# A change to a kernel

A Trainium2 kernel in raw Bass. Each change is traced through the code before it is run; then its result is given, and at the end why.

## The inputs

From the reference program:

~~~python
D_MODEL = 1024
BATCH = 1
SEQ = 256
DEPTH = 2
CTX_LEN = 256
GRID_W = 64
N_MOD = 6
CONV_DIM = 512
CONV_K = 31
MLA_HEADS = 8
Q_LORA = 384
KV_LORA = 256
QK_NOPE = 64
QK_ROPE = 32
V_HEAD = 64
QK_HEAD = QK_NOPE + QK_ROPE
AXIS_PAIRS = QK_ROPE // 4
ROPE_THETA = 10000.0
SOFTMAX_SCALE = 1.0 / math.sqrt(QK_HEAD)
Q_BLOCK = 128
GMLP_DIM = 512
GMLP_GROUPS = 8
GMLP_GROUP_DIM = GMLP_DIM // GMLP_GROUPS
CHUNK = 128
N_BRANCH = 3
COL_Q = 2 * CONV_DIM
COL_KV = COL_Q + Q_LORA
COL_KR = COL_KV + KV_LORA
COL_GM = COL_KR + QK_ROPE
COL_GATE = COL_GM + 2 * GMLP_DIM
IN_DIM = COL_GATE + N_BRANCH * D_MODEL
D_FF = 2816
N_EXPERTS = 8
TOP_K = 2
D_FF_EXPERT = 3584
MOE_BLOCK = 128
N_DENSE_LAYERS = (DEPTH + 1) // 2
N_MOE_LAYERS = DEPTH // 2
RMS_EPS = 1e-6
LN_EPS = 1e-5
kernel_name = "hybrid_conv_mla_gmlp_moe_dit"
~~~

The reference program's inputs, by name, type and shape:

~~~text
x: float32 [1, 256, 1024]
c: float32 [1, 1024]
ctx: float32 [1, 256, 1024]
c_ctx: float32 [1024]
w_mod: float32 [2, 1024, 6144]
b_mod: float32 [2, 6144]
norm_g: float32 [2, 4, 1024]
w_in: float32 [2, 1024, 5792]
b_gate: float32 [2, 3072]
conv_dw: float32 [2, 31, 512]
conv_db: float32 [2, 512]
conv_ln_g: float32 [2, 512]
conv_ln_b: float32 [2, 512]
w_conv_out: float32 [2, 512, 1024]
q_norm_g: float32 [2, 384]
w_uq: float32 [2, 384, 768]
kv_norm_g: float32 [2, 256]
w_ukv: float32 [2, 256, 1024]
w_attn_out: float32 [2, 512, 1024]
gmlp_ln_g: float32 [2, 512]
gmlp_ln_b: float32 [2, 512]
w_spatial: float32 [2, 8, 128, 128]
b_spatial: float32 [2, 8, 128]
w_gmlp_out: float32 [2, 512, 1024]
w_out: float32 [2, 1024, 1024]
ffn_w13: float32 [1, 1024, 5632]
ffn_w2: float32 [1, 2816, 1024]
router_w: float32 [1, 1024, 8]
moe_w13: float32 [1, 8, 1024, 7168]
moe_w2: float32 [1, 8, 3584, 1024]
~~~

## The kernel

This version passes the check below. Parts that the changes do not touch are left out, as marked.

~~~python
from contextlib import ExitStack
import numpy as np
import concourse.bass as bass
from concourse import mybir
F32 = mybir.dt.float32
F32R = mybir.dt.float32r
I32 = mybir.dt.int32
U32 = mybir.dt.uint32
ACT = mybir.ActivationFunctionType
ALU = mybir.AluOpType
AX = mybir.AxisListType
P = 128
D = 1024
KD = D // P
LAT = 256
# ... lines 16 to 28 left out
EXPERTS = 8
FFE = 3584
SLOTS = 128
# ... lines 32 to 39 left out
SCALE = QK_HEAD ** -0.5
# ... lines 41 to 50 left out
NB = 7
HN = FFE // NB
KQ = HN // P
STEPS = []
for _q in range(1, NB + 1):
# ... lines 56 to 61 left out
    STEPS += [("w2", _q - 1, 0), ("w2", _q - 1, 1)]
STEPS.insert(STEPS.index(("a", NB - 1, 0)), ("gather", 0, 0))
def parts_of(kind):
# ... lines 65 to 70 stand in the diff
ECH = KD // 2 * HN
EN = 6 * NB
EN_LAST = len(LAST_CHUNKS)
ERAW = 6
ESPLIT = 6
BLOCKS_MIN, BLOCKS_MAX = 4, 11
BLOCKS = BLOCKS_MAX + 1
RC = 468
VECS = 6
# ... lines 80 to 86 left out
MOD_COL = 256
# ... lines 88 to 136 left out
SQ_ALL = 2 * (KD + 5 + 4 + 4 + KD + KD) + KD
# ... lines 138 to 145 left out
def build(nc, A, out):
    with ExitStack() as ctx:
        at = [16512]
        def place(name, shape, dt, where=None):
            size = 4 * int(np.prod(shape[1:]))
            if where is None:
                where = at[0]
                at[0] += (size + 31) // 32 * 32
            return nc.alloc_sbuf_tensor_at(name, shape, dt, offset=where)
        def sem(name):
            return ctx.enter_context(nc.semaphore(name))
        hres = place("hres", [P, KD, TOK], F32)
        par = [place(f"par{L}", [P, NPAR], F32) for L in range(LAYERS)]
        ident = place("ident", [P, P], F32)
        ones = place("ones", [P, P], F32)
        rope = place("rope", [P, LAT], F32)
# ... lines 162 to 164 left out
        eps = place("eps", [P, 2], F32)
        rstd = place("rstd", [P, TOK], F32)
        rdiag = rstd[:, 0:2 * P].rearrange("p (t q) -> p t q", t=2)
# ... lines 168 to 174 stand in the diff
        negmax = place("negmax", [P, 2], F32)
        rsum = place("rsum", [P, 2], F32)
        rinv = place("rinv", [P, 4], F32)
        rowmax = place("rowmax", [P, 2], F32)
        moe_base = at[0]
        cst = place("cst", [P, KD, 32], F32)
        cs32 = place("cs32", [P, KD, 2], F32, at[0] + 1024)
        modrow = [place(f"modrow{i}", [P, 256], F32) for i in range(2)]
        base = at[0]
# ... lines 184 to 197 left out
        at[0] = gm0
# ... lines 199 to 244 left out
        fT = place("fT", [P, KD, LAT], F32, ring_c[3])
        at[0] = ring_a[4] + 4 * ECH
        rc = place("rc", [P, RC], F32)
        hTl = place("hTl", [P, KQ, SLOTS], F32R, ring_a[4] + 4 * ECH)
        at[0] = ring_a[4] + 4 * ECH + 4 * HN
        rw = place("rw", [P, KD, EXPERTS], F32)
        rrp = place("rrp", [P, 2, BLOCKS], F32)
        wtp = place("wtp", [P, 2, BLOCKS + 1], F32)
        ids_f = place("ids_f", [P, BLOCKS], F32)
        ids_i = place("ids_i", [P, BLOCKS], I32)
        niter_i = place("niter_i", [P, 2], I32)
        assert at[0] <= ah_at, (at[0], ah_at)
        U = rc[:, 0:128]
        tri = rc[:, 128:400].rearrange("p (b c) -> p b c", b=17)
        eid16, thr16, roff16 = rc[:, 400:416], rc[:, 416:432], rc[:, 432:448]
# ... lines 260 to 268 stand in the diff
        prod17 = place("prod17", [P, 17, 16], F32, at[0] - 4 * 2 * BLOCKS * 16)
        top = place("top", [P, 2, 8], F32)
        topi = place("topi", [P, 2, 8], U32)
        topf = place("topf", [P, 2, 8], F32)
        oh1 = place("oh1", [P, 2, 8], F32)
        oh2 = place("oh2", [P, 2, 8], F32)
# ... lines 275 to 278 left out
        wt8 = place("wt8", [P, 2, 8], F32)
        wt16 = place("wt16", [P, 2, 2, 8], F32)
        valid = place("valid", [P, 2, 8], F32)
        bsel = place("bsel", [P, 16], F32)
        before = place("before", [P, 17], F32)
        assert at[0] <= r0 + 2 * 4 * HN, (at[0], r0)
# ... lines 285 to 291 stand in the diff
        S = place("S", [P, 2, SLOTS], F32, wsT_at)
# ... lines 293 to 299 stand in the diff
        acc_bank = ps[0:2]
        STAT, MISC = ps[2], ps[3]
        sc_bank = ps[4:6]
# ... lines 303 to 308 stand in the diff
        xt_landed = sem("xt_landed")
        layer_landed = sem("layer_landed")
# ... lines 311 to 327 left out
        sq_ready = sem("sq_ready")
# ... lines 329 to 359 left out
        e_lo = sem("e_lo")
        e_used = sem("e_used")
# ... lines 362 to 369 stand in the diff
        rank_psum = sem("rank_psum")
        niter_ready = sem("niter_ready")
# ... lines 372 to 380 left out
        hT_hi = sem("hT_hi")
        hT_lo = sem("hT_lo")
        y_hi = sem("y_hi")
        y_lo = sem("y_lo")
        sct_psum = sem("sct_psum")
# ... lines 386 to 391 stand in the diff
            return par[L][:, c:c + n]
        def streams(n):
            return [(0, LAT, 0)] + ([(LAT, TOK, 1)] if n == TOK else [])
        def live(L):
            return TOK if L < LAYERS - 1 else LAT
        def mod_bank(v):
            return (STAT if v in MOD_ATT[0] + MOD_ATT[1] else sc_bank[v % 2])[:, 0:256]
# ... lines 399 to 424 left out
        def _(sp):
# ... lines 426 to 440 left out
            for c in range(total):
# ... lines 442 to 448 left out
                if c == RAW - 1:
                    sp.dma_start(ident[:], A["ident"]).then_inc(const_landed, 16)
# ... lines 451 to 460 left out
            sp.dma_start(rw[:], A["rw"]).then_inc(const_landed, 16)
# ... lines 462 to 468 left out
            with sp.Fori(0, n_last) as it:
                this = sp.value_load(ids_i[0:1, bass.ds(it, 1)], min_val=0, max_val=EXPERTS - 1)
                following = sp.value_load(ids_i[0:1, bass.ds(it + 1, 1)], min_val=0, max_val=EXPERTS - 1)
                for c in range(EN):
                    sp.wait_ge(e_lo, it * EN + (EPRE + c + 1))
# ... lines 474 to 477 left out
            for m in range(ERAW, EN_LAST):
                sp.wait_ge(e_lo, n_last * EN + (EPRE + m - ERAW + 1))
                fetch(A["moe"][bass.ds(this, 1)], stored(ECHUNKS.index(LAST_CHUNKS[m])), EPRE + m)
            sp.wait_ge(e_lo, n_last * EN + (EPRE + EN_LAST))
            for half in range(2):
                sp.wait_ge(fin_ready, KD // 2 * (half + 1))
                ks = slice(KD // 2 * half, KD // 2 * (half + 1))
                sp.dma_start(out[:, ks, :], hres[:, ks, 0:LAT]).then_inc(out_landed, 16)
            sp.wait_ge(out_landed, 32)
        @block.gpsimd
        def _(pool):
# ... lines 489 to 501 left out
            for i in range(MOD_ATT_1 * KD, LAYERS * VECS * KD):
                pool.wait_ge(mod_used, max(i - MOD_A + 1, MOD_ATT_1 * KD))
# ... lines 504 to 511 stand in the diff
            def mm3(dst, wh, wl, xh, xl, first, last):
                pe.matmul(dst, wh, xh, start=first, stop=False, skip_group_check=True)
                pe.matmul(dst, wh, xl, start=False, stop=False, skip_group_check=True)
                return pe.matmul(dst, wl, xh, start=False, stop=last, skip_group_check=True)
# ... lines 516 to 524 left out
            def column_tile(key, xh, xl, nk, ntok, off=0, acc=None, wait_x=None, signal=chunk_used):
                wh, wl = weights(key)
                b = bank(acc or key)
                for k in range(nk):
                    if wait_x is not None:
                        pe.wait_ge(x_lo, wait_x[k])
                    cols = slice(off + k * P, off + (k + 1) * P)
# ... lines 532 to 534 left out
            def column_pair(keys, xh, xl, wait_x, ntok):
                ws = [weights(key) for key in keys]
                bs = [bank(key) for key in keys]
                for k in range(KD):
                    pe.wait_ge(x_lo, wait_x[k])
                    cols = slice(k * P, (k + 1) * P)
# ... lines 541 to 561 left out
            def sum_squares(nk, src, ntok, quarters=False):
                stat_bank()
                if quarters:
                    for k in range(nk):
                        pe.wait_ge(sq_ready, n.next(sq_ready))
# ... lines 567 to 570 left out
                for k in range(nk):
                    pe.wait_ge(sq_ready, n.next(sq_ready))
# ... lines 573 to 605 left out
            for L in range(LAYERS):
# ... lines 607 to 618 left out
                else:
# ... lines 620 to 624 left out
                    for k in range(KD):
                        pe.wait_ge(sq_ready, n.next(sq_ready))
# ... lines 627 to 658 left out
                wh, wl = weights(("uk", L))
                for j in range(4):
                    b = bank(("uk", L, j))
                    for k in range(2):
                        cols = slice(k * 512 + j * P, k * 512 + (j + 1) * P)
# ... lines 664 to 666 left out
                def queries(j):
                    wh, wl = weights(("uq", L, j))
                    for hh_ in range(2):
                        b = bank(("uq", L, j, hh_))
                        for k in range(3):
                            cols = slice((k * 2 + hh_) * P, (k * 2 + hh_ + 1) * P)
# ... lines 673 to 686 left out
                def turn(u):
# ... lines 688 to 716 left out
                wh, wl = weights(("uv", L))
# ... lines 718 to 792 left out
                for f in range(8):
# ... lines 794 to 796 left out
                    if f >= 1:
                        pe.wait_ge(sq_ready, n.next(sq_ready))
                        add_squares(ysq[:, (f - 1) % 2, 0:nq], nq, f == 1, False).then_inc(ysq_used, 1)
                pe.wait_ge(sq_ready, n.next(sq_ready))
                add_squares(ysq[:, 1, 0:nq], nq, False, True).then_inc(sumsq_psum, 1)
                n.next(sumsq_psum)
                if L == 0:
# ... lines 804 to 808 left out
                    for k in range(KD):
                        pe.wait_ge(sq_ready, n.next(sq_ready))
# ... lines 811 to 822 left out
                if L == 0:
# ... lines 824 to 826 left out
                    for g, ng in enumerate(FF_GROUPS):
# ... lines 828 to 839 left out
                        for f in range(8):
# ... lines 841 to 843 left out
                            if g == 2 and f >= 1:
                                pe.wait_ge(sq_ready, n.next(sq_ready))
                                add_squares(fh[:, (f - 1) % 2, :], TOK, f == 1, False).then_inc(ysq_used, 1)
                        k0 += ng
                    pe.wait_ge(sq_ready, n.next(sq_ready))
                    add_squares(fh[:, 1, :], TOK, False, True).then_inc(sumsq_psum, 1)
                    n.next(sumsq_psum)
# ... lines 851 to 859 stand in the diff
                        k = 4 * half + i
# ... lines 861 to 872 stand in the diff
            pe.matmul(STAT[:, 8:16], ones[:], mask[:, 0, :], start=True, stop=False, skip_group_check=True)
            pe.matmul(STAT[:, 8:16], U[:], mask[:, 1, :], start=False, stop=True, skip_group_check=True)
            pe.matmul(STAT[:, 16:24], ones[:], mask[:, 0, :], start=True, stop=False, skip_group_check=True)
            pe.matmul(STAT[:, 16:24], ones[:], mask[:, 1, :], start=False, stop=True,
                      skip_group_check=True).then_inc(rank_psum, 1)
# ... lines 878 to 886 left out
            def product13(which, it, c, count):
                if count is not None:
                    pe.wait_ge((silu_done, h_done)[which], count)
                for k in range(KD):
                    if k % 4 == 0:
                        pe.wait_ge(e_lo, it * EN + (c + k // 4 + 1))
                    wh, wl = ehi[(c + k // 4) % ESPLIT], elo[(c + k // 4) % ESPLIT]
                    cols = slice(k % 4 * HN, (k % 4 + 1) * HN)
# ... lines 895 to 907 left out
            product13(1, 0, 2, None)
            pe.wait_ge(niter_ready, 1)
# ... lines 910 to 918 stand in the diff
                    cols = slice(half * 512, half * 512 + 512)
                    pe.matmul(b[:], STr[:, t, :], yh[:, cols], start=True, stop=False, skip_group_check=True)
                    pe.matmul(b[:], STr[:, t, :], yl[:, cols], start=False, stop=True,
                              skip_group_check=True).then_inc(sct_psum, 1)
            def iteration(it, steps):
                c = EPRE
                for kind, q, half in steps:
# ... lines 926 to 929 left out
                    elif kind == "gather":
                        pe.wait_ge(s_ready, it + 2)
                        pe.wait_ge(sct_done, it * 4 + 4)
                        gather()
                    elif kind == "turn":
                        pe.wait_ge(h_done, it * NB + (q + 1))
                        for i in range(KQ):
                            mm = pe.transpose(ps[4][:, i * P:(i + 1) * P], hq[:, i * P:(i + 1) * P], ident[:])
                        mm.then_inc(hT_psum, 1)
                    elif kind == "w2":
                        if half == 0:
                            pe.wait_ge(hT_lo, it * NB + (q + 1))
                        elif q == 0:
# ... lines 943 to 951 stand in the diff
                        if (kind, q) == ("a", NB):
                            pe.wait_ge(xg_lo, it * 2 + 4)
                        product13(("a", "g").index(kind), it, c, it * NB + q)
# ... lines 955 to 961 left out
            for pair in range(4):
                for i in range(2):
                    k = 2 * pair + i
                    for t in range(2):
                        mm = pe.matmul(ps[4 + pair][:, i * LAT + t * P:i * LAT + (t + 1) * P],
                                       macc[:, t, k * P:(k + 1) * P], rdiag[:, t, :], start=True, stop=True,
                                       skip_group_check=True)
                mm.then_inc(mt_psum, 1)
        @block.scalar
        def _(act):
            n = Counts()
            hi_done = [0]
            def round_to(c_last):
                while hi_done[0] <= min(c_last, len(CHUNK) - 1):
# ... lines 976 to 979 left out
                    nc.scalar.copy(whi[c % SPLIT][:], raw[c % RAW][:]).then_inc(w_hi, 1)
                    hi_done[0] += 1
            def chain(ins):
                ins.then_inc(act_chain, 1)
                act.wait_ge(act_chain, n.next(act_chain))
# ... lines 985 to 997 left out
            def root(ntok, inv_n, which):
                act.wait_ge(sumsq_psum, n.next(sumsq_psum))
                nc.scalar.activation(std[:, 0:ntok], STAT[:, 0:ntok], ACT.Sqrt, bias=eps[:, which:which + 1],
                                     scale=inv_n).then_inc(std_ready, 1)
            def affine_hi(which, ntok, dst, chunks_at=()):
                for k in range(KD):
                    if k in chunks_at:
                        round_to(hi_done[0])
                    for lo, hi, s in streams(ntok):
                        act.wait_ge(norm_t, n.next(norm_t))
                        nc.scalar.activation(dst[:, k, lo:hi], t16[:, k, lo:hi], ACT.Identity,
                                             bias=modT[:, s, 24 * which + k:24 * which + k + 1]).then_inc(x_hi, 1)
            def pre_squares(of_residual):
                for k in range(KD):
                    if of_residual:
                        act.wait_ge(res_ready, n.next(res_ready))
                    nc.scalar.activation(t16[:, k, :], hres[:, k, :], ACT.Square).then_inc(sq_ready, 1)
            def round_e(it, c):
                act.wait_ge(raw_e[c % ERAW], (it * (EN // ERAW) + (c // ERAW + 1)) * 16)
                if not (isinstance(it, int) and c < ESPLIT):
                    act.wait_ge(e_used, it * EN + (c - ESPLIT + 1))
                nc.scalar.copy(ehi[c % ESPLIT][:], eraw[c % ERAW][:]).then_inc(e_hi, 1)
            def copy_rows(v):
# ... lines 1021 to 1023 left out
                nc.scalar.copy(modrow[v % 2][:], mod_bank(v)).then_inc(mod_rows, 1)
# ... lines 1025 to 1027 left out
            for L in range(LAYERS):
# ... lines 1029 to 1044 left out
                def low_rank(t, name, ntok):
                    b, free = await_acc((name, L))
                    nc.scalar.copy(c32[:, t, 0:ntok], b[:, 0:ntok]).then_inc(free, 1)
                    act.wait_ge(free, ACC[(name, L)] // 2 + 1)
                    nc.scalar.activation(sq5[:, t, 0:ntok], c32[:, t, 0:ntok], ACT.Square).then_inc(sq_ready, 1)
# ... lines 1050 to 1064 left out
                nc.scalar.copy(krt[64:96, 0, LAT:TOK], b[64:96, LAT:TOK]).then_inc(sig_ready, 1)
                for t in range(3):
                    low_rank(2 + t, f"q{t}", nq)
                def low_norm(tiles, ntok, g_name):
                    for t in tiles:
                        act.wait_ge(norm_t, n.next(norm_t))
                        nc.scalar.copy(cnh[:, t, 0:ntok], sq5[:, t, 0:ntok]).then_inc(x_hi, 1)
# ... lines 1072 to 1091 left out
                def take_queries(j):
                    for hh_ in range(2):
# ... lines 1094 to 1097 left out
                        nc.scalar.copy(qT_of(j)[0:64, hh_, 0:nq], b[0:64, 0:nq]).then_inc(sig_ready, 1)
                taken(act, ("ca", L, 3))
                take_queries(0)
                for t in range(4):
                    key = ("uv", L, t)
                    b, free = await_part(key, ("uv", L)) if t < 3 else await_acc(key, ("uv", L))
                    nc.scalar.copy(V[:, t, :], b[:]).then_inc(free, 1)
                for s in range(len(units) + 4):
                    if s and s % KD == 0 and s // KD <= len(MOD_ATT[L]):
                        copy_rows(MOD_ATT[L][s // KD - 1])
                    if 2 <= s <= len(units) + 1:
# ... lines 1109 to 1113 left out
                        nc.scalar.copy(pT[:, u % 2, 0:hi - lo], TB[:, 0:hi - lo]).then_inc(pt_ready, 1)
                    if s < len(units):
# ... lines 1116 to 1119 left out
                        nc.scalar.activation(pr[:, s % 2, 0:hi - lo], sc_bank[s % 2][:, 0:hi - lo], ACT.Exp,
                                             bias=negmax[:, s % 2:s % 2 + 1], scale=SCALE,
                                             accum_out=rsum[:, s % 2:s % 2 + 1]).then_inc(exp_ready, 1)
# ... lines 1123 to 1125 left out
                    if 3 <= s <= len(units) + 2:
# ... lines 1127 to 1130 left out
                        nc.scalar.activation(otok[:, t, 64 * h:64 * h + 64], o_bank[u % 2][:, 0:VH], ACT.Copy,
                                             scale=rinv[:, u % 4:u % 4 + 1]).then_inc(o_ready, 1)
                    if out_j is not None:
                        b = acc_bank[ACC[("ot", L, out_j)] % 2]
                        nc.scalar.copy(oh[:, out_j, 0:nq], b[:, 0:nq]).then_inc(x_hi, 1)
# ... lines 1136 to 1140 left out
                for i in range(4):
                    b, free = await_acc(("gu", L, i))
                    nc.scalar.activation(uT[:, i, 0:nq], b[:, 0:nq], ACT.Gelu_apprx_tanh).then_inc(free, 1)
                    if i == 0:
                        for k in range(4):
                            act.wait_ge(sub_ready, n.next(sub_ready))
                            nc.scalar.activation(sq4[:, k, 0:nq], vT[:, k, 0:nq], ACT.Square).then_inc(sq_ready, 1)
                    if i == 1:
                        root(nq, 1.0 / CONV, 1)
                    if i == 2:
                        for k in range(4):
                            act.wait_ge(norm_t, n.next(norm_t))
                            nc.scalar.activation(vT[:, k, 0:nq], vT[:, k, 0:nq], ACT.Identity,
                                                 bias=p_(L, "gmlp_ln_b", k),
                                                 scale=p_(L, "gmlp_ln_g", k)).then_inc(vt_ready, 1)
                round_to(CHUNK[("gu", L, 3)] + 2)
                for c in range(nq // P):
                    act.wait_ge(vt_psum, n.next(vt_psum))
                    nc.scalar.copy(vtok[:, c, :], TB[:]).then_inc(vtok_ready, 1)
                for i in range(4):
                    act.wait_ge(sub_ready, n.next(sub_ready))
                    nc.scalar.activation(sq4[:, i, 0:nq], cacc[:, i, 0:nq], ACT.Square).then_inc(sq_ready, 1)
                for i in range(4):
                    act.wait_ge(sp_done, 4 * L + i + 1)
                    nc.scalar.copy(gmh[:, i, 0:nq], uT[:, i, 0:nq]).then_inc(x_hi, 1)
                for f in range(8):
                    for b_ in range(3):
                        b, free = await_acc(("gate", L, f, b_))
                        nc.scalar.activation(gsig[:, b_, 0:nq], b[:, 0:nq], ACT.Sigmoid,
                                             bias=p_(L, "b_gate", 8 * b_ + f)).then_inc(free, 1)
                        if (f, b_) == (0, 0):
                            root(nq, 1.0 / CONV, 1)
                        if (f, b_) == (0, 1):
                            for i in range(4):
                                act.wait_ge(norm_t, n.next(norm_t))
                                nc.scalar.activation(vT[:, i, 0:nq], cacc[:, i, 0:nq], ACT.Silu,
                                                     bias=p_(L, "conv_ln_b", i),
                                                     scale=p_(L, "conv_ln_g", i)).then_inc(vt_ready, 1)
                                act.wait_ge(vt_ready, 8 * L + 4 + i + 1)
                                nc.scalar.copy(uch[:, i, 0:nq], vT[:, i, 0:nq]).then_inc(x_hi, 1)
                    round_to(CHUNK[("brg", L, f)] + 2)
                    act.wait_ge(norm_t, n.next(norm_t))
                    nc.scalar.copy(mh[:, f, 0:nq], msum[:, f % 2, 0:nq]).then_inc(x_hi, 1)
                for f in range(8):
                    b, free = await_acc(("out", L, f))
                    nc.scalar.copy(y16[:, f, 0:nq], b[:, 0:nq]).then_inc(free, 1)
# ... lines 1187 to 1189 left out
                    nc.scalar.activation(ysq[:, f % 2, 0:nq], y16[:, f, 0:nq], ACT.Square).then_inc(sq_ready, 1)
# ... lines 1191 to 1194 left out
                for k in range(KD):
                    act.wait_ge(res_ready, n.next(res_ready))
                    nc.scalar.activation(t16[:, k, 0:nq], hres[:, k, 0:nq], ACT.Square).then_inc(sq_ready, 1)
                root_quarters(nq)
                if L == 0:
# ... lines 1200 to 1203 left out
                    for g, ng in enumerate(FF_GROUPS):
                        for i in range(ng):
# ... lines 1206 to 1212 left out
                            nc.scalar.copy(hh[:, i, :], fh[:, k % 2, :]).then_inc(x_hi, 1)
                            if k == KD:
                                copy_rows(MOD_GAP + 2)
                        for f in range(8):
                            b, free = await_acc(("f2", g, f))
                            if g == 2:
# ... lines 1219 to 1221 left out
                                nc.scalar.activation(fh[:, f % 2, :], y16[:, f, :], ACT.Square).then_inc(sq_ready, 1)
# ... lines 1223 to 1225 left out
            round_e(0, 1)
            for k in range(KD):
# ... lines 1228 to 1235 stand in the diff
                    nc.scalar.copy(ftok(t, 4 * half, 4), ps[4 + 2 * t + half][:].rearrange("p (k f) -> p k f", k=4)
                                   ).then_inc(ft_ready, 1)
            def copy_gathered(k):
                for half in range(2):
                    act.wait_ge(g_psum, k + (half + 1))
                    nc.scalar.copy(xgh[:, 4 * half:4 * half + 4, :],
                                   ps[6 + half][:].rearrange("p (k s) -> p k s", k=4)).then_inc(xg_hi, 1)
            def copy_slots(k):
                act.wait_ge(st_psum, k)
                nc.scalar.copy(STr[:], MISC[:, 0:2 * P].rearrange("p (t s) -> p t s", t=2)).then_inc(st_ready, 1)
            def silu(it, c, count):
# ... lines 1247 to 1249 left out
                nc.scalar.activation(sact[:], acc_bank[0][:, 0:HN], ACT.Silu).then_inc(silu_done, 1)
# ... lines 1251 to 1262 left out
            n_iter = act.value_load(niter_i[0:1, 0:1], min_val=BLOCKS_MIN, max_val=BLOCKS_MAX)
            n_last = act.value_load(niter_i[0:1, 1:2], min_val=BLOCKS_MIN - 1, max_val=BLOCKS_MAX - 1)
            def round_next(it, c, steps):
                if steps is STEPS or c < EPRE + EN_LAST:
                    round_e(it, c)
            def iteration(it, steps):
                c = EPRE
                for kind, q, half in steps:
                    if (kind, half) == ("scatter", 1):
# ... lines 1272 to 1278 stand in the diff
                            act.wait_ge(e_used, it * EN + (c + 1))
                            act.wait_ge(sct_psum, it * 4 + 4)
                            nc.scalar.copy(yh[:, half * 512:half * 512 + 512], (STAT, MISC)[half][:]
                                           ).then_inc(y_hi, 1)
                    elif kind in ("a", "g"):
                        round_next(it, c + ESPLIT, steps)
                        if kind == "a":
                            silu(it, c, it * NB + q)
                        if (kind, q) == ("g", NB - 1) and steps is STEPS:
                            act.wait_ge(e_used, it * EN + (c + 2))
                            copy_gathered(it * 2 + 2)
                        round_next(it, c + ESPLIT + 1, steps)
                    c += parts_of(kind)
# ... lines 1292 to 1303 stand in the diff
            n = Counts()
            lo_done = [0]
            taps_left = []
            def rest_to(c_last):
                while lo_done[0] <= min(c_last, len(CHUNK) - 1):
                    c = lo_done[0]
                    dve.wait_ge(w_hi, c + 1)
                    dve.tensor_tensor(wlo[c % SPLIT][:], raw[c % RAW][:], whi[c % SPLIT][:].bitcast(F32),
                                      ALU.subtract).then_inc(w_lo, 1)
                    lo_done[0] += 1
            def chain(ins):
                ins.then_inc(dve_chain, 1)
                dve.wait_ge(dve_chain, n.next(dve_chain))
# ... lines 1317 to 1327 left out
            def invert_quarters(ntok):
                dve.wait_ge(std_ready, n.next(std_ready))
                dve.reciprocal(rstd[:, 0:ntok // 4], std[:, 0:ntok // 4]).then_inc(rs_ready, 1)
                dve.wait_ge(rb_psum, n.next(rb_psum))
            def lo_of(dst, x, hi_part):
                dve.wait_ge(x_hi, n.next(x_hi))
                dve.tensor_tensor(dst, x, hi_part.bitcast(F32), ALU.subtract).then_inc(x_lo, 1)
# ... lines 1335 to 1381 left out
            def modulation(L, lo, hi, turned=None):
                dve.wait_ge(modcol_done, turned or VECS * L + hi // 8)
                cols = column_bank(VECS * L + lo // 8)[:, MOD_COL:MOD_COL + 96].rearrange("p (m s) -> p s m", s=2)
# ... lines 1385 to 1389 left out
                for s in range(2):
                    for w in range(2):
                        scale, gate = slice(24 * w + 8, 24 * w + 16), slice(24 * w + 16, 24 * w + 24)
# ... lines 1393 to 1401 left out
            for L in range(LAYERS):
# ... lines 1403 to 1482 left out
                for s in range(len(units) + 4):
# ... lines 1484 to 1498 left out
                    if out_j is not None:
                        dve.wait_ge(x_hi, n.next(x_hi))
                        a = ACC[("ot", L, out_j)]
                        dve.tensor_tensor(ol[:, out_j, 0:nq], acc_bank[a % 2][:, 0:nq],
                                          oh[:, out_j, 0:nq].bitcast(F32), ALU.subtract).then_inc(acc_free[a % 2], 1)
# ... lines 1504 to 1509 left out
                def centre(x):
                    chain(dve.tensor_scalar(rstd[:, 0:nq], STAT[:, 0:nq], 1.0 / CONV, None, ALU.mult))
                    for i in range(4):
                        dve.tensor_tensor(x[:, i, 0:nq], x[:, i, 0:nq], rstd[:, 0:nq], ALU.subtract).then_inc(sub_ready, 1)
# ... lines 1514 to 1547 left out
                for f in range(8):
# ... lines 1549 to 1564 left out
                    dve.tensor_tensor(m0, m0, gsig[:, 2, 0:nq], ALU.add).then_inc(norm_t, 1)
# ... lines 1566 to 1571 left out
                if L == 0:
# ... lines 1573 to 1575 left out
                    for g, ng in enumerate(FF_GROUPS):
# ... lines 1577 to 1584 left out
                        for f in range(8):
# ... lines 1586 to 1588 left out
                            else:
                                dve.tensor_tensor(y16[:, f, :], b[:], y16[:, f, :], ALU.add).then_inc(free, 1)
# ... lines 1591 to 1599 left out
            def rest_e(it, c):
                dve.wait_ge(e_hi, it * EN + (c + 1))
                dve.tensor_tensor(elo[c % ESPLIT][:], eraw[c % ERAW][:], ehi[c % ESPLIT][:].bitcast(F32),
                                  ALU.subtract).then_inc(e_lo, 1)
            def rest_gathered(k):
                for half in range(2):
                    dve.wait_ge(xg_hi, k + (half + 1))
                    dve.tensor_tensor(xgl[:, 4 * half:4 * half + 4, :],
                                      ps[6 + half][:].rearrange("p (k s) -> p k s", k=4),
                                      xgh[:, 4 * half:4 * half + 4, :].bitcast(F32), ALU.subtract).then_inc(xg_lo, 1)
            def hidden(it, c, q):
                dve.wait_ge(e_used, it * EN + (c + 2))
                dve.wait_ge(silu_done, it * NB + (q + 1))
                dve.tensor_tensor(hq[:], acc_bank[1][:], sact[:], ALU.mult).then_inc(h_done, 1)
            def slots_of(x, col):
                dve.tensor_scalar(S[:, 0, :], iota[:], x[:, 0, col], None, ALU.is_equal)
                dve.tensor_scalar(S[:, 1, :], iota[:], x[:, 1, col], None, ALU.is_equal).then_inc(s_ready, 1)
            def per_token(x):
                return x.rearrange("p (o c) -> p o c", o=1).broadcast_to([P, 2, 8])
# ... lines 1619 to 1625 stand in the diff
            chain(dve.tensor_tensor(oh1[:], per_token(idx8), topf[:, :, 0:1].broadcast_to([P, 2, 8]), ALU.is_equal))
            chain(dve.tensor_tensor(oh2[:], per_token(idx8), topf[:, :, 1:2].broadcast_to([P, 2, 8]), ALU.is_equal))
            dve.tensor_tensor(mask[:], oh1[:], oh2[:], ALU.add).then_inc(mask_ready, 1)
            dve.wait_ge(mask_ready, 1)
            dve.tensor_tensor(ew[:, 0:2].rearrange("p (t o) -> p t o", o=1), top[:, :, 1:2], top[:, :, 0:1],
                              ALU.subtract).then_inc(e_exp, 1)
# ... lines 1632 to 1654 left out
            dve.tensor_scalar(niter_i[:, 1:2], before[:, 16:17], 1.0, None, ALU.subtract).then_inc(niter_ready, 1)
            dve.wait_ge(niter_ready, 1)
            def of_blocks(dst, src16):
                chain(dve.tensor_tensor(
                    prod[:], choose[:].rearrange("p (o b) c -> p o b c", o=1).broadcast_to([P, 2, BLOCKS, 16]),
                    src16.rearrange("p t (o r) e -> p t o (r e)", o=1).broadcast_to([P, 2, BLOCKS, 16]), ALU.mult))
                chain(dve.tensor_reduce(dst, prod[:], AX.X, ALU.add))
            chain(dve.tensor_tensor(rr16[:], rr[:].rearrange("p t (o e) -> p t o e", o=1).broadcast_to([P, 2, 2, 8]),
                                    roff16.rearrange("p (o r e) -> p o r e", o=1, r=2).broadcast_to([P, 2, 2, 8]),
                                    ALU.subtract))
            of_blocks(rrp[:], rr16[:])
# ... lines 1666 to 1671 stand in the diff
            chain(dve.tensor_scalar(ew[:, 4:6], ew[:, 2:4], 1.0, None, ALU.add))
            chain(dve.reciprocal(ew[:, 6:8], ew[:, 4:6]))
            chain(dve.tensor_tensor(ew[:, 4:6], ew[:, 2:4], ew[:, 6:8], ALU.mult))
            def of_tokens(x):
                return x.rearrange("p (t o) -> p t o", o=1).broadcast_to([P, 2, 8])
            chain(dve.tensor_tensor(oh1[:], oh1[:], of_tokens(ew[:, 6:8]), ALU.mult))
            chain(dve.tensor_tensor(oh2[:], oh2[:], of_tokens(ew[:, 4:6]), ALU.mult))
            chain(dve.tensor_tensor(wt8[:], oh1[:], oh2[:], ALU.add))
# ... lines 1680 to 1689 stand in the diff
                    dve.wait_ge(sct_psum, it * 4 + (m + 1))
                    dve.scalar_tensor_tensor(macc[:, t, cols], ps[5 + m % 3][:], wtp[:, t, bass.ds(it, 1)],
                                             macc[:, t, cols], ALU.mult, ALU.add).then_inc(sct_done, 1)
            def rest_next(it, c, steps):
                if steps is STEPS or c < EPRE + EN_LAST:
                    rest_e(it, c)
            def iteration(it, steps):
                c = EPRE
                for kind, q, half in steps:
                    if kind == "scatter":
                        add_rows(it, half)
                        if half and steps is STEPS:
                            dve.wait_ge(st_ready, it + 2)
# ... lines 1703 to 1710 stand in the diff
                            dve.wait_ge(y_hi, it * 2 + (half + 1))
                            cols = slice(half * 512, half * 512 + 512)
                            dve.tensor_tensor(yl[:, cols], (STAT, MISC)[half][:], yh[:, cols].bitcast(F32),
                                              ALU.subtract).then_inc(y_lo, 1)
                    elif kind in ("a", "g"):
                        rest_next(it, c + ESPLIT, steps)
                        if kind == "g":
                            hidden(it, c, q)
                        if (kind, q) == ("g", NB - 1) and steps is STEPS:
                            rest_gathered(it * 2 + 2)
                        rest_next(it, c + ESPLIT + 1, steps)
                    c += parts_of(kind)
            with dve.Fori(0, n_last) as it:
                iteration(it, STEPS)
# ... lines 1725 to 1730 stand in the diff
                ins = dve.tensor_scalar(rdiag[:, t, :], ident[:], rcol[:, t:t + 1], None, ALU.mult)
            ins.then_inc(rdiag_ready, 1)
            for k in range(KD):
                dve.wait_ge(mt_psum, k // 2 + 1)
                dve.scalar_tensor_tensor(hres[:, k, 0:LAT], ps[4 + k // 2][:, k % 2 * LAT:(k % 2 + 1) * LAT],
                                         modc[:, 3, 0, k:k + 1], hres[:, k, 0:LAT], ALU.mult, ALU.add
# ... lines 1737 to 1782 left out
def expert_chunks(a):
    w13 = a["moe_w13"][0].reshape(EXPERTS, 2, KD // 2, P, 2, NB, HN)
    w2 = a["moe_w2"][0].reshape(EXPERTS, NB, KQ, P, 2, 512)
    out = np.empty((EXPERTS, EN, P, ECH), np.float32)
    for c, (kind, q, half, p) in enumerate(ECHUNKS):
# ... lines 1788 to 1835 left out
~~~

## The check

Each version is built for the chip and then run in the instruction-level simulator with its race detector on. The run must end, and the outputs must be finite and agree with the reference within bounds. A version can fail by a data race, a semaphore race, a deadlock, NaN or inf, wrong values, a read of memory that it has not written, or a refusal by the build. The simulator fills memory that was never written with NaN and refuses most reads of bytes that still belong to an earlier tile.

## Change 1, to the kernel above

~~~diff
--- before.py
+++ after.py
@@ -65,6 +65,8 @@
     return {"a": 2, "g": 2, "w2": 1}.get(kind, 0)
 ECHUNKS = [(*_s, _p) for _s in STEPS for _p in range(parts_of(_s[0]))]
 LAST_STEPS = [_s for _s in STEPS if _s[0] != "gather" and not (_s[0] in ("a", "g") and _s[1] == NB)]
+LAST_STEPS.remove(("turn", NB - 1, 0))
+LAST_STEPS.insert(LAST_STEPS.index(("w2", NB - 2, 1)), ("turn", NB - 1, 0))
 LAST_CHUNKS = [(*_s, _p) for _s in LAST_STEPS for _p in range(parts_of(_s[0]))]
 EPRE = 4
 EFIRST = ECHUNKS.index(("a", NB, 0, 0))
@@ -168,7 +170,7 @@
         std_at = at[0]
         std = place("std", [P, TOK], F32)
         rcol = place("rcol", [P, 2], F32)
-        fin_sq = place("fin_sq", [P, 2], F32)
+        fin_sq = place("fin_sq", [P, 6], F32)
         wsT_at = at[0]
         wsT = place("wsT", [P, 8, P], F32)
         bsp = place("bsp", [P, 4, P], F32)
@@ -260,9 +262,11 @@
         blk, idx8 = rc[:, 448:448 + BLOCKS], rc[:, 460:468]
         at[0] = ring_c[8] + 4 * ECH
         xgh = place("xgh", [P, KD, SLOTS], F32R)
-        lgT = place("lgT", [8, LAT], F32, at[0])
         xgl = place("xgl", [P, KD, SLOTS], F32R)
         sact = place("sact", [P, HN], F32, std_at)
+        last_h, last_l = xgh[:, 0:KQ, :], xgl[:, 0:KQ, :]
+        def turned(q, steps):
+            return (last_h, last_l) if q == NB - 1 and steps is LAST_STEPS else (hTh, hTl)
         r0 = at[0]
         choose = place("choose", [P, BLOCKS, 16], F32)
         prod = place("prod", [P, 2, BLOCKS, 16], F32)
@@ -285,7 +289,6 @@
         at[0] = r0
         hq = place("hq", [P, HN], F32)
         hTh = place("hTh", [P, KQ, SLOTS], F32R)
-        y_at = at[0]
         yh = place("yh", [SLOTS, D], F32R)
         yl = place("yl", [SLOTS, D], F32R)
         macc = place("macc", [P, 2, D], F32)
@@ -293,7 +296,6 @@
         STr = place("STr", [P, 2, P], F32R, wsT_at + 1024)
         iota = place("iota", [P, SLOTS], F32, wsT_at + 2048)
         assert at[0] <= nc.sbuf_usable_end, at[0]
-        msq = place("msq", [P, D], F32, y_at)
         def ftok(t, k, nk=1):
             return hres[:, k:k + nk, LAT + t * P:LAT + (t + 1) * P]
         ps = [ctx.enter_context(nc.psum_tensor(f"bank{i}", [P, 512], F32)) for i in range(8)]
@@ -303,6 +305,7 @@
         TB = ps[6]
         o_bank = (ps[7], ps[3])
         RB = ps[7]
+        lg_bank = (MISC, ps[0])
         const_landed = sem("const_landed")
         ones_landed = sem("ones_landed")
         par_landed = sem("par_landed")
@@ -362,8 +365,6 @@
         ft_in = sem("ft_in")
         ft_psum = sem("ft_psum")
         ft_ready = sem("ft_ready")
-        log_psum = sem("log_psum")
-        lgt_ready = sem("lgt_ready")
         lg_psum = sem("lg_psum")
         e_exp = sem("e_exp")
         mask_ready = sem("mask_ready")
@@ -386,6 +387,7 @@
         sct_done = sem("sct_done")
         mt_psum = sem("mt_psum")
         fin_ready = sem("fin_ready")
+        fin_sum = sem("fin_sum")
         out_landed = sem("out_landed")
         def p_(L, name, i=0, n=1):
             c = PCOL[name] + i
@@ -504,8 +506,10 @@
                 fetch_att(i)
             pool.wait_ge(chunk_used, len(CHUNK))
             pool.memset(macc[:], 0.0)
-            pool.memset(yh[:].bitcast(F32), 0.0)
-            pool.memset(yl[:].bitcast(F32), 0.0).then_inc(y_lo, 1)
+            for half in range(2):
+                cols = slice(512 * half, 512 * half + 512)
+                pool.memset(yh[:, cols].bitcast(F32), 0.0)
+                pool.memset(yl[:, cols].bitcast(F32), 0.0).then_inc(y_lo, 1)
         @block.tensor
         def _(pe):
             n = Counts()
@@ -851,9 +855,10 @@
             pe.wait_ge(const_landed, 16 * (n_const + 3))
             for k in range(KD):
                 pe.wait_ge(ft_in, k + 1)
-                mm = pe.matmul(MISC[0:8, 0:LAT], rw[:, k, :], fT[:, k, :], start=(k == 0), stop=(k == KD - 1),
-                               skip_group_check=True)
-            mm.then_inc(log_psum, 1)
+                for t in range(2):
+                    mm = pe.matmul(lg_bank[t][:, 0:EXPERTS], fT[:, k, t * P:(t + 1) * P], rw[:, k, :], start=(k == 0),
+                                   stop=(k == KD - 1), skip_group_check=True)
+            mm.then_inc(lg_psum, 1)
             for t in range(2):
                 for half in range(2):
                     for i in range(4):
@@ -861,12 +866,6 @@
                         mm = pe.transpose(ps[4 + 2 * t + half][:, i * P:(i + 1) * P], fT[:, k, t * P:(t + 1) * P],
                                           ident[:])
                     mm.then_inc(ft_psum, 1)
-                    if (t, half) == (0, 0):
-                        pe.wait_ge(lgt_ready, 1)
-                        for u in range(2):
-                            mm = pe.matmul(MISC[:, LAT + 8 * u:LAT + 8 * u + 8], lgT[:, u * P:(u + 1) * P],
-                                           ident[0:8, 0:8], start=True, stop=True, skip_group_check=True)
-                        mm.then_inc(lg_psum, 1)
             pe.wait_ge(mask_ready, 1)
             stat_bank()
             pe.matmul(STAT[:, 0:8], U[:], mask[:, 0, :], start=True, stop=True, skip_group_check=True)
@@ -910,9 +909,10 @@
             n_iter = pe.value_load(niter_i[0:1, 0:1], min_val=BLOCKS_MIN, max_val=BLOCKS_MAX)
             n_last = pe.value_load(niter_i[0:1, 1:2], min_val=BLOCKS_MIN - 1, max_val=BLOCKS_MAX - 1)
             def scatter(it, last):
-                pe.wait_ge(y_lo, it * 2 + 1)
                 for m in (3,) if last else range(3):
                     half, t = m // 2, m % 2
+                    if m % 2 == 0:
+                        pe.wait_ge(y_lo, it * 2 + (half + 1))
                     b = ps[5 + m % 3]
                     if last:
                         pe.wait_ge(sct_done, it * 4 + 1)
@@ -943,9 +943,10 @@
                             pe.wait_ge(st_ready, it + 2)
                         pe.wait_ge(e_lo, it * EN + (c + 1))
                         wh, wl = ehi[c % ESPLIT], elo[c % ESPLIT]
+                        th, tl = turned(q, steps)
                         for k in range(KQ):
                             cols = slice(k * 512, (k + 1) * 512)
-                            mm = mm3((STAT, MISC)[half][:], hTh[:, k, :], hTl[:, k, :], wh[:, cols], wl[:, cols],
+                            mm = mm3((STAT, MISC)[half][:], th[:, k, :], tl[:, k, :], wh[:, cols], wl[:, cols],
                                      q == 0 and k == 0, q == NB - 1 and k == KQ - 1)
                         mm.then_inc(e_used, 1)
                     else:
@@ -1228,8 +1229,6 @@
                 act.wait_ge(norm_t, n.next(norm_t))
                 nc.scalar.activation(fT[:, k, :], t16[:, k, 0:LAT], ACT.Identity,
                                      bias=modT[:, 0, 24 + k:25 + k]).then_inc(ft_in, 1)
-            act.wait_ge(log_psum, 1)
-            nc.scalar.copy(lgT[:], MISC[0:8, 0:LAT]).then_inc(lgt_ready, 1)
             for t in range(2):
                 for half in range(2):
                     act.wait_ge(ft_psum, 2 * t + half + 1)
@@ -1272,7 +1271,8 @@
                         copy_slots(it + 2)
                     elif kind == "turn":
                         act.wait_ge(hT_psum, it * NB + (q + 1))
-                        nc.scalar.copy(hTh[:], ps[4][:].rearrange("p (k s) -> p k s", k=KQ)).then_inc(hT_hi, 1)
+                        nc.scalar.copy(turned(q, steps)[0][:], ps[4][:].rearrange("p (k s) -> p k s", k=KQ)
+                                       ).then_inc(hT_hi, 1)
                     elif kind == "w2":
                         round_next(it, c + ESPLIT, steps)
                         if q == NB - 1:
@@ -1292,12 +1292,16 @@
             with act.Fori(0, n_last) as it:
                 iteration(it, STEPS)
             iteration(n_last, LAST_STEPS)
-            for t in range(2):
-                act.wait_ge(sct_done, n_iter * 4 + 4)
-                nc.scalar.activation(msq[:], macc[:, t, :], ACT.Square, accum_out=fin_sq[:, t:t + 1]
+            chain(nc.scalar.activation(std[:, 2:3], eps[:, 0:1], ACT.Sqrt))
+            for m in range(4):
+                t, half = m % 2, m // 2
+                act.wait_ge(sct_done, n_iter * 4 + (m + 1))
+                nc.scalar.activation(hq[:], macc[:, t, 512 * half:512 * half + 512],
+                                     ACT.Square, accum_out=fin_sq[:, 2 * half + t:2 * half + t + 1]
                                      ).then_inc(sq_ready, 1)
-                act.wait_ge(sq_ready, SQ_ALL + t + 1)
-            nc.scalar.activation(std[:, 0:2], fin_sq[:], ACT.Sqrt, bias=eps[:, 0:1], scale=1.0 / D
+                act.wait_ge(sq_ready, SQ_ALL + m + 1)
+            act.wait_ge(fin_sum, 1)
+            nc.scalar.activation(std[:, 0:2], fin_sq[:, 4:6], ACT.Sqrt, bias=eps[:, 0:1], scale=1.0 / D
                                  ).then_inc(std_ready, 1)
         @block.vector
         def _(dve):
@@ -1619,7 +1623,7 @@
             rest_e(0, 0)
             dve.wait_ge(lg_psum, 1)
             for t in range(2):
-                lg = MISC[:, LAT + 8 * t:LAT + 8 * t + 8]
+                lg = lg_bank[t][:, 0:EXPERTS]
                 chain(dve.max(top[:, t, :], lg))
                 chain(dve.max_index(topi[:, t, :], top[:, t, :], lg))
             chain(dve.tensor_copy(topf[:], topi[:]))
@@ -1666,6 +1670,9 @@
             rest_e(0, 3)
             rest_e(0, 4)
             rest_e(0, 5)
+            hidden(0, 2, 0)
+            rest_e(0, ESPLIT)
+            rest_e(0, ESPLIT + 1)
             n_iter = dve.value_load(niter_i[0:1, 0:1], min_val=BLOCKS_MIN, max_val=BLOCKS_MAX)
             n_last = dve.value_load(niter_i[0:1, 1:2], min_val=BLOCKS_MIN - 1, max_val=BLOCKS_MAX - 1)
             dve.wait_ge(e_exp, 2)
@@ -1680,10 +1687,8 @@
             chain(dve.tensor_copy(wt16[:], wt8[:].rearrange("p t (o e) -> p t o e", o=1).broadcast_to([P, 2, 2, 8])))
             chain(dve.memset(wtp[:, :, 0:1], 0.0))
             of_blocks(wtp[:, :, 1:], wt16[:])
-            for c in range(ESPLIT, ESPLIT + EPRE - 1):
+            for c in range(ESPLIT + 2, ESPLIT + EPRE):
                 rest_e(0, c)
-            hidden(0, 2, 0)
-            rest_e(0, ESPLIT + EPRE - 1)
             def add_rows(it, last):
                 for m in (3,) if last else range(3):
                     t, cols = m % 2, slice(m // 2 * 512, m // 2 * 512 + 512)
@@ -1703,8 +1708,9 @@
                             slots_of(rrp, bass.ds(it + 1, 1))
                     elif kind == "turn":
                         dve.wait_ge(hT_hi, it * NB + (q + 1))
-                        dve.tensor_tensor(hTl[:], ps[4][:].rearrange("p (k s) -> p k s", s=P),
-                                          hTh[:].bitcast(F32), ALU.subtract).then_inc(hT_lo, 1)
+                        th, tl = turned(q, steps)
+                        dve.tensor_tensor(tl[:], ps[4][:].rearrange("p (k s) -> p k s", s=P),
+                                          th[:].bitcast(F32), ALU.subtract).then_inc(hT_lo, 1)
                     elif kind == "w2":
                         rest_next(it, c + ESPLIT, steps)
                         if q == NB - 1:
@@ -1725,6 +1731,8 @@
             iteration(n_last, LAST_STEPS)
             add_rows(n_iter, 0)
             add_rows(n_iter, 1)
+            dve.wait_ge(sq_ready, SQ_ALL + 4)
+            dve.tensor_tensor(fin_sq[:, 4:6], fin_sq[:, 0:2], fin_sq[:, 2:4], ALU.add).then_inc(fin_sum, 1)
             dve.wait_ge(std_ready, n.next(std_ready))
             chain(dve.reciprocal(rcol[:], std[:, 0:2]))
             for t in range(2):
~~~

### Trace

1. The hunks in order.
   - LAST_STEPS: ("turn", NB-1, 0) moves in front of ("w2", NB-2, 1).
   - fin_sq grows from 2 to 6 columns.
   - lgT goes; last_h/last_l alias xgh/xgl; turned() picks the buffers.
   - y_at and msq go.
   - lg_bank = (MISC, ps[0]).
   - Semaphores log_psum and lgt_ready go; fin_sum comes.
   - Pool memsets of yh/yl are split by half, so y_lo gets two increments.
   - PE logits go token-major into lg_bank, and the lgT matmuls go.
   - scatter waits on y_lo per half; w2 takes turned().
   - ACT drops the lgT copy, its turn uses turned(), and the final squares work per quarter.
   - DVE reads lg_bank; hidden(0, 2, 0), rest_e(0, 6) and rest_e(0, 7) move before the weight computation; turn uses turned(); fin_sum is added.

2. Layout. fin_sq takes 24 bytes against 8 and both round to 32, so nothing shifts. lgT and msq had explicit addresses and never moved at[0]. HN = 3584/7 = 512 and KQ = 4, so xgh[:, 0:4, :] is [128, 4, 128], the shape of hTh and of the same dtype F32R.

3. Does the earlier turn break its neighbours? turn has no parts, so LAST_CHUNKS keeps its order. For q = 6, ACT writes last_h after hT_psum, which follows the PE transposes, which wait for `h_done >= it * NB + 7`. hidden waited for `e_used >= it * EN + (c + 2)`, so the last product reading xgh/xgl is over. hTh stays intact for w2(5, 1). ps[4] was last read by DVE for q = 5, and PE passed `pe.wait_ge(hT_lo, it * NB + (q + 1))` at w2(5, 0) before the moved turn. No cycle appears: the w2(5, 0) rounding needs only chunk c used, and PE gives that before it reaches the turn.

4. y_lo counts. Pool gives 2 and each iteration gives 2. scatter(0): m=0 waits for 1, m=2 waits for 2, both from Pool. scatter(3): half 0 waits for 7 = 2 + 4 + 1, the first half of iteration 2; half 1 waits for 8, both halves. scatter(n_iter) waits for 2n+1 and 2n+2, the total. m=3 follows m=2 in PE order. ACT overwrites yh only after `sct_psum >= it * 4 + 4`. The counts agree.

5. Logits. lhsT is fT[:, k, 128 tokens], rhs is rw[:, k, :] with 8 columns, so the output is [128, 8]. The two groups are open together but in different banks, so their start flags do not clear each other. Is ps[0] free? Its last "out" tile was copied to y16 by ACT, squared and passed to PE through sq_ready, long before ft_in. PE next writes ps[0] in product13, after `pe.wait_ge(mask_ready, 1)`, and mask follows both max/max_index reads through chain. This closes.

6. Final norm. The ACT square for m waits for sct_done 4n+m+1. The quarters are m=0 (t0, half 0), m=1 (t1, half 0), m=2 and m=3, stored in columns 0, 1, 2, 3. The DVE sum of columns 0:2 and 2:4 gives both tokens, after SQ_ALL + 4; fin_sum guards the Sqrt. hq as scratch is written after sct_done, which follows the final scatters, hence after the last transposes of hq. The dummy Sqrt to std[:, 2:3] aliases sact (sact starts at std_at). Its last reader is hidden for q = 6, and ACT has since waited for hT_psum, which follows h_done. This closes too.

7. The moved DVE block. New order: rest_e(0, 3..5), hidden(0, 2, 0), rest_e(0, 6), rest_e(0, 7), loads, the e_exp wait, weights on ew, oh1, oh2, wt8, wt16, then `of_blocks(wtp[:, :, 1:], wt16[:])`, then rest_e(0, 8..9). EPRE = 4 and ESPLIT = 6, so every chunk 0..9 is still covered once. Waits of hidden: e_used 4 and silu_done 1. PE needs e_lo up to 4 for these, already given, so no deadlock shows here.

8. Which bytes does hidden write? `dve.tensor_tensor(hq[:], acc_bank[1][:], sact[:], ALU.mult)`. The placement is `at[0] = r0` and then `hq = place("hq", [P, HN], F32)`, so hq covers r0 .. r0+2048. But `r0 = at[0]` is followed by `choose = place("choose", [P, BLOCKS, 16], F32)`: 12*16*4 = 768 bytes, r0 .. r0+768. Then prod: 2*12*16*4 = 1536 bytes, r0+768 .. r0+2304. So hq lies on all of choose and on most of prod.

9. Are choose and prod dead by then? No. of_blocks multiplies by `choose[:]` into `prod[:]`, and its wtp call stands after the moved hidden. In the old order hidden came after it. Now choose holds h values instead of one-hot block choices, so wtp[:, :, 1:] receives sums of wrong products.

10. The other direction. hidden increments h_done to 1. PE in iteration 0 waits at turn 0 for `h_done >= 1` and transposes hq[:, i*P:(i+1)*P]. After hidden, DVE writes prod at r0+768 .. r0+2304, bytes that belong to hq columns 192 to 511. DVE's waits between are e_hi 7 and 8, e_exp 2 and its own chain; none depends on the PE turn. The rounding of chunks 6 and 7 needs only e_used 1 and 2. So the PE read of hq and the DVE write of prod have no order.

11. A further pair. The router temporaries after prod (top, oh1, wt8, wt16) sit below r0+4096, under hTh at r0+2048. ACT writes hTh at turn 0 after hT_psum 1, which now needs no end of the DVE weight work, except where PE's early steps happen to wait. The e_lo counts up to 8 that a and g of q = 1 need are now given before the weights, so this access is unordered as well. The step list between is partly left out, but turn 0 is bound only to h_done in the printed lines.

12. Could the printed waits force PE late enough? A scatter in the early steps would wait for sct_done from add_rows, which DVE runs after of_blocks. Lines 56 to 61 are left out, so the place of scatter before or after turn 0 is not seen. If it stood before turn 0 with a sct_done wait, the prod write would be ordered before the transposes and only wrong values would remain; its first half waits on y_lo alone, and its m=3 waits for sct_done 1. That tempers the race finding, not the corruption.

13. Weighing. The corruption of choose is certain on every schedule and would end in finite but wrong weights. The missing order between DVE's prod and router accesses and PE's hq read or ACT's hTh write would be reported during the run, before outputs are compared. The forecast is failure, most likely first as a data race on the bytes of hq/prod, with wrong values the alternative.

Verdict before the run: it fails with a data race (chance of passing: 3 in 100).

### Result

The version read memory that it had not written, or went out of bounds.

~~~text
RuntimeError: Attempt to read data for sbuf tensor choose_178 (id: 135) accessed memory that's potentially conflicting with
  - hq_195 (line 156, 
~~~

## Trying a fix

Steps 8 and 9 of the trace found it: `choose_178` (id 135) is the one-hot table read by `of_blocks`, and `hq_195` the tile the moved `hidden(0, 2, 0)` wrote over it. The message is cut after `line 156,`. The repair must order `hidden` after the last `of_blocks`.

~~~diff
--- before.py
+++ after.py
@@ -1671,5 +1671,4 @@
             rest_e(0, 4)
             rest_e(0, 5)
-            hidden(0, 2, 0)
             rest_e(0, ESPLIT)
             rest_e(0, ESPLIT + 1)
@@ -1688,4 +1687,5 @@
             chain(dve.memset(wtp[:, :, 0:1], 0.0))
             of_blocks(wtp[:, :, 1:], wt16[:])
+            hidden(0, 2, 0)
             for c in range(ESPLIT + 2, ESPLIT + EPRE):
                 rest_e(0, c)
~~~

The chained reduce into `wtp` now ends every use of `choose`, `prod` and `wt16` before `hq` is written, and `h_done` holds back PE's turn 0 and so ACT's `hTh` write. Chunks 6 and 7 stay early; their rounding needs only `e_used` 1 and 2. The order of `e_lo` is unchanged. The main risk is a second fault in the untested last turn, logits or final norm, where the traced waits and counts appear to close. Chance of passing: 85 in 100.

The patched version passed the check.

The run confirms that the check passes with `hidden(0, 2, 0)` after the last `of_blocks`; the patched version was not run on a chip. This cures the fault and gives up only the place of `hidden` ahead of the weight computation; both run on the Vector engine. "must order" is too strong: separate bytes would also do. "needs only `e_used` 1 and 2" is false: `round_e` also waits on `raw_e`. Keeping chunks 6 and 7 early was not tested alone.

## Why change 1 failed

The deciding rule is the check's own: the simulator refuses most reads of bytes that still belong to another tile. Before the change these lines were safe: `hidden(0, 2, 0)` stood after the last reader of `choose`, and that reader is chained.

A chip would be harmed too: by the code, both accesses are on one engine in that program order, so the block weights `wtp` would be built from hidden values. That outcome was not run.

The trace in hindsight. Step 13 went wrong in turning steps 8 and 9 into a verdict: it granted that the corruption was certain, yet ranked the possible race on `hq`/`prod` first, with wrong values as the alternative. The check refuses most reads of bytes that belong to another tile, this one among them, and needs no race for it.

Step 9 also errs in treating `prod` as live: `of_blocks` rewrites `prod` before reducing it, so of the two only `choose` carried data across.

Step 10 leaves out the same `raw_e` wait, and it gives `hq` all of r0+768 .. r0+2304, though `hq` ends at r0+2048. The conclusion of step 3 holds, but its reason does not apply: by `round_next`, the last iteration rounds nothing at `w2(5, 0)`, because `c + ESPLIT` is 44 there and `EPRE + EN_LAST` is 42.

Steps 10 and 11 name a possible second fault, `prod` against the PE read of `hq` and the router tensors against `hTh`. No run shows it, and their flat claim of no order rests on the left-out lines 56 to 61, as step 12 notes. In the patched version the tensors still share bytes, but `h_done` follows the chained weight work, and turn 0 waits for `h_done`.

To carry over. When a change moves a write earlier, or a read later, in a kernel that places tensors by hand, list every tensor on the written bytes and find its reads. If one is ordered after the write, and its tensor is not written again in between, forecast the simulator's refusal of that read, unless it is one that the check lets through, ahead of wrong values or a possible race that comes later in the run.
